# A change to a kernel

A Trainium2 kernel in raw Bass. Each change is traced through the code before it is run; then its result is given, and at the end why.

## The inputs

From the reference program:

~~~python
D_MODEL = 1024
BATCH = 1
SEQ = 256
DEPTH = 2
P_DIM = 256
D_FF = 2816
ML_HEADS = 4
ML_QK_DIM = 64
ML_V_DIM = 128
ML_CHUNK = 64
SW_Q_HEADS = 8
SW_KV_HEADS = 2
SW_HEAD_DIM = 64
WINDOW = 128
REL_BUCKETS = 32
REL_MAX_DIST = 128
EPS = 1e-6
ML_QK_W = ML_HEADS * ML_QK_DIM
ML_V_W = ML_HEADS * ML_V_DIM
SW_Q_W = SW_Q_HEADS * SW_HEAD_DIM
SW_KV_W = SW_KV_HEADS * SW_HEAD_DIM
SPLITS = (ML_QK_W, ML_QK_W, ML_V_W, ML_V_W, ML_HEADS, ML_HEADS, SW_Q_W, SW_KV_W, SW_KV_W, D_MODEL, D_MODEL)
D_IN = 2 * ML_QK_W + 2 * ML_V_W + 2 * ML_HEADS + SW_Q_W + 2 * SW_KV_W + 2 * D_MODEL
D_MIX = D_MODEL
D_CONV = D_MIX // 4
D_POOL = D_MIX // 4
D_ATTN = D_MIX // 2
N_HEADS = 4
HEAD_DIM = D_ATTN // (2 * N_HEADS)
V_DIM = 2 * HEAD_DIM
CONV_WIDTH = 31
POOL_WINDOWS = (2, 4, 8, 16)
N_POOL_GROUPS = len(POOL_WINDOWS)
POOL_GROUP_DIM = D_POOL // N_POOL_GROUPS
D_FF_2 = 256 * ((8 * D_MODEL // 3 + 255) // 256)
D_IN_2 = 2 * D_CONV + D_POOL + 3 * D_ATTN
Q_BLOCK = 128
def setup_inputs(seed=0):
    out = dict(first_inputs(seed))
    for name, value in second_inputs(seed + 1).items():
        if name != "x":
            out[name + "_2"] = value
    return out
def setup_inputs(seed=0):
    import zlib
    import numpy as np
    out = dict(_drawn_inputs(seed))
    spreads = {}
    factors = {'b_igate': 64.0,
     'q_norm': 5.946,
     'k_norm': 4.553,
     'sinks': 8.0,
     'ple_norm': 3.219,
     'ffn1_norm_2': 4.734,
     'mix_norm_2': 2.669,
     'conv_dw_bias_2': 4.148,
     'conv_ln_gain_2': 7.411,
     'conv_ln_bias_2': 7.102,
     'q_norm_2': 5.892,
     'k_norm_2': 5.709,
     'lambda_q1_2': 5.548,
     'lambda_k1_2': 3.854,
     'attn_subln_2': 5.222,
     'ffn2_norm_2': 6.426}
    for name, (base, spread) in spreads.items():
        noise = np.random.default_rng([zlib.crc32(name.encode()), seed]).standard_normal(out[name].shape)
        drawn = base * np.exp(spread * noise) if base else spread * noise
        out[name] = __import__('jax').numpy.asarray(drawn.astype(out[name].dtype))
    for name, factor in factors.items():
        out[name] = (out[name] * factor).astype(out[name].dtype)
    return out
~~~

## The kernel

This version passes the check below. Parts that the changes do not touch are left out, as marked.

~~~python
import math
from contextlib import ExitStack
import numpy as np
import concourse.bass as bass
from concourse import mybir
F32 = mybir.dt.float32
F32R = mybir.dt.float32r
BF16 = mybir.dt.bfloat16
ALU = mybir.AluOpType
ACT = mybir.ActivationFunctionType
AXX = mybir.AxisListType.X
P = 128
D = 1024
S = 256
KD = D // P
FF = 2816
NF = FF // P
EPS = 1e-6
UC = 1024
NEG = -1.0e30
RAW_SLOTS = 4
W_SLOTS = 5
# ... lines 23 to 29 stand in the diff
TO_FFN = [4, 5, 6, 7, 0, 1, 2, 3]
TO_MIX = [4, 5, 6, 7, 4, 5, 6, 7]
TO_GATE = [4, 5, 6, 7, 6, 7, 6, 7]
AFTER_GATE = [0, 2, 4, 5, 1, 3, 0, 2]
MIXED = [4, 6, 0, 2, 5, 7, 4, 6]
PLACE = [0, 1, 6, 7, 2, 3, 4, 5]
IN_X = list(range(KD))
LAST = 14
WARM_UP = (8, 5)
TAP_SLOTS = 8
def spans(items):
    out, at = {}, 0
    for name, n in items:
        out[name] = (at, at + n)
        at += n
    return out, at
def ffn_order():
    order = [("gu", 0, 0), ("gu", 1, 0), ("gu", 0, 1), ("gu", 1, 1)]
    for f in range(2, NF):
        order += [("gu", f, 0), ("gu", f, 1)]
        if f > 2:
            order.append(("o", f - 3, 0))
    return order + [("o", f, 0) for f in range(NF - 3, NF)]
SHARED = {
    "turned": "xt rt kt_p qkt_p sqt_p pt_p hbt hat mt at_p yt pair qt kt",
    "small_product": "brow gate_p win_p val_p score_p rec_p map_p val2_p pool_p",
    "evicted": "qk skv mv mo g00 g01 g10 g11 v uph zsig",
    "sigmoid": "sig sig_mo sg",
    "high": "rrow brow_out xh hh hbh hah mh pool_h yh conv_h ph",
    "sums": "gsum usum gated mul rcopy hr",
    "low": "xl hl hbl hal ml pool_l yl conv_l pl upl",
    "left": "qkT kT sqT qT kT2 pt_a aT zp",
    "squares": "ss key_a q_sq hA_sq q_sq2 k_sq2 val2_a",
    "exps": "pexp es em E mexp lam_a",
    "means": "norm_v q_v q2_v k2_v hA_v y_v",
    "heads": "sq qn kn z zn",
    "mixed": "a b m pg",
    "attention": "logit win_v pt_v prn",
    "memory": "rec_v hA Wt",
    "maps": "map_v rec2_v diff yn dT",
    "roots": "r post_r r11 key_r q_r hA_r q2_r k2_r y_r conv_r",
    "set": "cold half rb1 ones z_pad",
    "posted": "x_post x_out",
    "key_v": "key_v",
}
SEMAPHORE = {event: name for name, events in SHARED.items() for event in events.split()}
class Signals:
    def __init__(self, make):
        self.make, self.sems, self.count, self.value, self.counting = make, {}, {}, {}, True
    def sem(self, name):
        if name not in self.sems:
            self.sems[name] = self.make("s_" + name)
            self.count[name] = 0
        return self.sems[name]
    def raised(self, event, key, by):
        name = SEMAPHORE.get(event, event)
        s = self.sem(name)
        self.count[name] += by
        self.value[(event,) + key] = self.count[name]
        return s, by
    def up(self, name, *key):
        return self.raised(name, key, 1)
    def landed(self, name, *key):
        return self.raised(name, key, 16)
    def at(self, event, *key):
        s = self.sem(SEMAPHORE.get(event, event))
        return s, 1 if self.counting else self.value[(event,) + key]
    def emit(self):
        self.counting = False
        for name in self.count:
            self.count[name] = 0
class Count:
    def op(self, *args, **kw):
        return self
    matmul = transpose = activation = tensor_tensor = scalar_tensor_tensor = tensor_scalar = tensor_copy = op
    tensor_reduce = tensor_tensor_reduce = tensor_tensor_scan = reciprocal = memset = dma_start = op
    bn_stats = bn_aggr = wait_ge = then_inc = op
class Once:
    def __init__(self, eng):
        self.eng, self.passed = eng, {}
    def wait_ge(self, sem, value):
        if self.passed.get(sem.name, 0) < value:
            self.passed[sem.name] = value
            self.eng.wait_ge(sem, value)
def program(nc, d, out):
    ctx = ExitStack()
    with ctx:
# ... lines 117 to 119 left out
        up, at, landed = signals.up, signals.at, signals.landed
# ... lines 121 to 262 left out
        def tensor(pe, w):
# ... lines 264 to 530 left out
                def out(c, j):
                    unit_job(u0 + 44 + c, j, 4, WIDE[j], XTh, XTl, [(c, 0)], m_ready, c == 0, False)
# ... lines 533 to 718 left out
            def mixer2(s, i, n, m, u0):
# ... lines 720 to 787 left out
                                                stop=c == 1 and part is upl)
                    ins.then_inc(*up("pool_p", i, j))
                    empties[b] = ("dT", i, j)
                def pool_groups(b):
                    for j in range(2):
                        w.wait_ge(*at("dT", i, j))
                    w.wait_ge(*at("wg", i))
                    fill(b)
                    for g in range(4):
                        ins = pe.matmul(pb[b][64 * (g % 2):64 * (g % 2) + 64, (g // 2) * S:(g // 2 + 1) * S],
                                        wg[0:64, g, :], dT[:, g // 2, g % 2, :], start=True, stop=True)
                    ins.then_inc(*up("pool_p", i, "y"))
                    empties[b] = [("pool_l", i, c) for c in range(2)]
                groups = [(0, 4, 512, 2, 0, "z"), (4, 4, 512, 2, 2, "qn"), (8, 4, 512, 2, 0, "kn"),
                          (12, 2, 256, 4, 2, "upl"), (14, 4, 512, 2, 0, "v")]
                def job(k, t):
                    for k0, count, ncols, per, b0, emptied in groups:
                        if k0 <= k < k0 + count:
                            j = k - k0
                            unit_job(u0 + k, t, 2, (t, b0 + t, 0, ncols), XTh, XTl,
                                     [(per * j + c, c * ncols) for c in range(per)], x_ready(n), j == 0, j == count - 1)
                            empties[b0 + t] = (emptied, i, t)
                def y_ready(c, t):
                    if c < 2:
                        w.wait_ge(*at("conv_l", i))
                    elif c < 4:
                        w.wait_ge(*at("pool_l", i, c - 2))
                    else:
                        w.wait_ge(*at("yl", i, t))
                def out(k, j):
                    unit_job(u0 + k, j, 4, WIDE[j], HTh, HTl, [(OUT2[k - 18], 0)], y_ready, k == 18, False)
                job(0, 0)
                turn_x(n, 6)
                turn_x(n, 4)
                turn_x(n, 5)
                turn_x(n, 7)
                job(0, 1)
                job(1, 0)
                job(1, 1)
                job(2, 0)
                job(2, 1)
                job(3, 0)
                job(3, 1)
                job(4, 0)
                job(4, 1)
                turn_z(4)
                job(5, 0)
                job(5, 1)
                job(6, 0)
                job(6, 1)
                job(7, 0)
                job(7, 1)
                job(8, 0)
                job(8, 1)
                job(9, 0)
                job(9, 1)
                job(10, 0)
                job(10, 1)
                job(11, 0)
                job(11, 1)
                job(12, 0)
                turn_head("q", q2, 0, 5)
                job(12, 1)
                turn_head("q", q2, 1, 6)
                job(13, 0)
                job(13, 1)
                job(14, 0)
                turn_head("k", k2, 0, 7)
                turn_head("k", k2, 1, 4)
                pooled(0, 5)
                logits(0, 0, (6, 2))
                logits(0, 2, (3, 7))
                pooled(1, 4)
                logits(1, 0, (5, 6))
                pool_groups(7)
                logits(1, 2, (4, 3))
                job(14, 1)
                job(15, 0)
                job(15, 1)
                job(16, 0)
# ... lines 868 to 878 stand in the diff
                turn_maps(1, 0, 5)
                turn_normed(4)
                out(18, 3)
                out(19, 0)
                out(19, 1)
                values(1, 5)
                out(19, 2)
                out(19, 3)
                out(20, 0)
                out(20, 1)
                out(20, 2)
                turn_y(0, 6)
                out(20, 3)
                out(21, 0)
                out(21, 1)
                turn_y(1, 7)
                out(21, 2)
                out(21, 3)
                out(22, 0)
                out(22, 1)
                out(22, 2)
                out(22, 3)
                out(23, 0)
                out(23, 1)
                out(23, 2)
                out(23, 3)
                tail(u0 + 24, HTh, HTl, [6, 7], y_ready, m)
            def warm_up(k):
                zero = sbuf_s[:, 0, 0, 0:P]
                for _ in range(WARM_UP[k]):
                    pe.matmul(pb[7][:, 0:P], zero, zero, start=True, stop=True)
            w.wait_ge(*at("cold"))
            warm_up(0)
            w.wait_ge(*at("ident"))
            for c in range(2):
                turn_x(0, c)
            warm_up(1)
            for s, (kind, layer, n, m, u0) in enumerate(stages):
                if kind == "ffn":
                    ffn(s, n, m, u0)
                elif kind == "mixer1":
                    mixer1(s, layer, n, m, u0)
                elif kind == "gate":
                    gate(s, layer, n, m, u0)
                else:
                    mixer2(s, layer, n, m, u0)
        def scalar(act, w):
            in_junk = []
            def copy(o, i, scale=1.0):
                return act.activation(o, i, ACT.Copy, scale=scale)
            def split(u):
                if u >= n_units:
                    return
                w.wait_ge(*at(f"raw{u % RAW_SLOTS}", u))
                if u >= W_SLOTS:
                    w.wait_ge(*at("used", u - W_SLOTS))
                c = cols[u]
                copy(whi[u % W_SLOTS][:, 0:c], raw[u % RAW_SLOTS][:, 0:c]).then_inc(*up("hi", u))
            def split_half(u, half):
                w.wait_ge(*at(f"half_in{2 * u + half}"))
                cut = slice(half * 512, half * 512 + 512)
                copy(whi[u][:, cut], raw[u][:, cut]).then_inc(*(up("hi", u) if half else up("hi", u, "a")))
            def step(u):
                split(u + AHEAD)
            def high_x(n, c):
                dst, _ = turned_into(n, c)
                w.wait_ge(*at("gcol"))
                if n == 11:
                    w.wait_ge(*at("pcol"))
                w.wait_ge(*at("xt", n, c))
                copy(dst, pb[banks_of(n)[c]][:, 0:S], gain_of(n)[:, c:c + 1]).then_inc(*up("xh", n, c))
            def square(n, name, ss, t):
                if n == 0:
                    for part in range(3):
                        w.wait_ge(*at(f"xin{part}"))
                else:
                    w.wait_ge(*x_event(n, t, 0))
                    w.wait_ge(*x_event(n, t, 1))
                if in_junk:
                    w.wait_ge(*at("ss", *in_junk[-1]))
# ... lines 959 to 1259 left out
            def mixer2(s, i, n, m, u0):
# ... lines 1261 to 1301 left out
                def v_out(t):
                    w.wait_ge(*at("r", n))
                    w.wait_ge(*ended(u0 + 17, t))
                    scaled(v2[:, t, :], pb[t][:, :], n, t).then_inc(*up("v", i, t))
                def pool_high(c, b):
                    w.wait_ge(*at("pool_p", i, "y"))
                    copy(HTh[:, 2 + c, :], pb[b][:, c * S:(c + 1) * S], (gp0, gp1)[c]).then_inc(*up("pool_h", i, c))
# ... lines 1309 to 1315 left out
                    copy(aT[:, t, (h0 // 2) * 512:(h0 // 2 + 1) * 512], pb[b][:, :]).then_inc(*up("aT", i, t, h0))
                def value_squares(t, b):
                    w.wait_ge(*at("val2_p", i, t))
                    w.wait_ge(*at("k2_v", i, "ss"))
                    act.activation(tmp2[:, t, :], pb[b][:, :], ACT.Square).then_inc(*up("val2_a", i, t))
                def conv_out(c, b):
                    w.wait_ge(*at("pair", i, "zn"))
                    act.activation(yc[:, c, :], pb[b][:, c * S:(c + 1) * S], ACT.Silu, scale=(lg0, lg1)[c],
                                   bias=(lb0, lb1)[c]).then_inc(*up("conv_a", i, "yc", c))
                def conv_high():
                    for c in range(2):
                        w.wait_ge(*at("conv_a", i, "yc", c))
                    copy(HTh[:, 0:2, :], yc).then_inc(*up("conv_h", i))
                def high_y(t, b):
                    w.wait_ge(*at("yt", i, t))
                    copy(HTh[:, 4:8, t * P:(t + 1) * P], four(pb[b][:, :]), gs).then_inc(*up("yh", i, t))
                square_x(n, 0)
                split(u0 + 0 + AHEAD)
                high_x(n, 4)
                high_x(n, 6)
                high_x(n, 5)
                split(u0 + 2 + AHEAD)
                high_x(n, 7)
                split(u0 + 1 + AHEAD)
                square_x(n, 1)
                split(u0 + 3 + AHEAD)
                split(u0 + 4 + AHEAD)
                z_gate(0)
                z_gate(1)
                split(u0 + 5 + AHEAD)
                conv_in(4)
                tap(2)
                tap(0)
                tap(1)
                tap(3)
                split(u0 + 6 + AHEAD)
                split(u0 + 7 + AHEAD)
                tap(4)
                tap(7)
                split(u0 + 8 + AHEAD)
                tap(5)
                tap(6)
                squares("q", 0, 7, 2)
                squares("q", 1, 7, 2)
                tap(12)
                lam_exp()
                tap(15)
                tap(8)
                tap(9)
                tap(11)
                split(u0 + 9 + AHEAD)
                tap(14)
                split(u0 + 11 + AHEAD)
                split(u0 + 10 + AHEAD)
                tap(13)
                squares("k", 0, 11, 0)
                squares("k", 1, 11, 0)
                split(u0 + 12 + AHEAD)
                tap(16)
                tap(10)
                turned("q", qT2, gq, 0, 5)
                split(u0 + 14 + AHEAD)
                tap(17)
                turned("q", qT2, gq, 1, 6)
                split(u0 + 13 + AHEAD)
                up_high(0)
                up_high(1)
                split(u0 + 15 + AHEAD)
                tap(18)
                turned("k", kT2, gk, 0, 7)
                turned("k", kT2, gk, 1, 4)
                tap(19)
                tap(21)
                tap(22)
                tap(23)
                tap(20)
                tap(24)
                exp(0, 5)
                exp(0, 7)
                exp(0, 6)
                tap(26)
                tap(25)
                pool_high(1, 7)
                exp(0, 4)
                exp(0, 1)
                exp(0, 2)
                tap(29)
                exp(0, 0)
                exp(0, 3)
                tap(27)
                pool_high(0, 7)
                exp(1, 6)
                tap(28)
                exp(1, 7)
                exp(1, 0)
# ... lines 1411 to 1421 stand in the diff
                split(u0 + 16 + AHEAD)
                split(u0 + 17 + AHEAD)
                value_squares(0, 7)
                turned_maps(1, 0, 5)
                turned_maps(1, 2, 6)
                conv_out(0, 4)
                conv_out(1, 4)
                conv_high()
                value_squares(1, 5)
                split(u0 + 18 + AHEAD)
                split(u0 + 20 + AHEAD)
                high_y(0, 6)
                split(u0 + 21 + AHEAD)
                high_y(1, 7)
                split(u0 + 23 + AHEAD)
                split(u0 + 22 + AHEAD)
                split(u0 + 24 + AHEAD)
                split(u0 + 25 + AHEAD)
                first_four(m)
            act.dma_start(ident[:, :], d["ident"]).then_inc(*landed("ident"))
            act.dma_start(gcol[:, :], d["gcol"]).then_inc(*landed("gcol"))
            w.wait_ge(*at("half"))
            act.activation(warm[:, :], cst[:, 0:1], ACT.Silu).then_inc(*up("warm"))
            for c in range(4):
                high_x(0, c)
                split_half(c // 2, c % 2)
            split(2)
            for c in range(4, 8):
                high_x(0, c)
            split(3)
            for s, (kind, layer, n, m, u0) in enumerate(stages):
                if kind == "ffn":
                    ffn(s, layer, n, m, u0)
                elif kind == "mixer1":
                    mixer1(s, layer, n, m, u0)
                elif kind == "gate":
                    gate(s, layer, n, m, u0)
                else:
                    mixer2(s, layer, n, m, u0)
            ends = col(3, "ss_end", 4)
            for t in range(2):
                for h in range(2):
                    w.wait_ge(*at("x", LAST, t, h))
                    w.wait_ge(*at("ss", *in_junk[-1]))
                    in_junk.append((LAST, t, h))
                    act.activation(junk[:, 0:512], X[:, t, h * 512:(h + 1) * 512], ACT.Square, scale=1.0 / 32.0,
                                   accum_out=ends[:, 2 * t + h:2 * t + h + 1]).then_inc(*up("ss", LAST, t, h))
            r_end = col(3, "r_end", 2)
            w.wait_ge(*at("post_r", LAST, 1))
            w.wait_ge(*at("x_gain", 1, 0))
            copy(y[:, 1, 0:512], y[:, 1, 0:512], r_end[:, 1:2]).then_inc(*up("out_a"))
            w.wait_ge(*at("out_a"))
            act.dma_start(out[P:2 * P, 0:512], y[:, 1, 0:512]).then_inc(*landed("out_last"))
        def vector(dve, w):
            def split(u):
                if u >= n_units:
                    return
                w.wait_ge(*at("hi", u))
                c = cols[u]
                dve.tensor_tensor(wlo[u % W_SLOTS][:, 0:c], raw[u % RAW_SLOTS][:, 0:c],
                                  whi[u % W_SLOTS][:, 0:c].bitcast(F32), ALU.subtract).then_inc(*up("lo", u))
            def split_half(u, half):
                w.wait_ge(*(at("hi", u) if half else at("hi", u, "a")))
                cut = slice(half * 512, half * 512 + 512)
                dve.tensor_tensor(wlo[u][:, cut], raw[u][:, cut], whi[u][:, cut].bitcast(F32), ALU.subtract).then_inc(
                    *(up("lo", u) if half else up("lo", u, "a")))
            def step(u):
                split(u + AHEAD)
            def axpy(o, a, s, b, op0, op1):
                return dve.scalar_tensor_tensor(out=o, in0=a, scalar=s, in1=b, op0=op0, op1=op1)
            def low_x(n, c):
                hi, lo = turned_into(n, c)
                w.wait_ge(*at("gcol"))
                w.wait_ge(*at("xh", n, c))
                axpy(lo, pb[banks_of(n)[c]][:, 0:S], gain_of(n)[:, c:c + 1], hi.bitcast(F32), ALU.mult,
                     ALU.subtract).then_inc(*up("xl", n, c))
            def mean(ss, v, count, extra, name, *key):
                dve.tensor_scalar(v, ss, 1.0 / (count * extra * extra), EPS / (extra * extra), ALU.mult,
                                  ALU.add).then_inc(*up(name, *key))
            def mean_x(n):
# ... lines 1502 to 2020 left out
            def mixer2(s, i, n, m, u0):
# ... lines 2022 to 2051 left out
                        w.wait_ge(*at("tap_v", i, j - 1))
                        axpy(acc[:, 0, :], s0, w0, acc[:, 0, :], ALU.mult, ALU.add).then_inc(*up("tap_v", i, j))
                def head_sum(name):
                    for t in range(2):
                        w.wait_ge(*at(name + "_sq2", i, t))
                    dve.tensor_reduce(col(i, "ss_" + name, 16), tmp2.rearrange("p t (h e) -> p (t h) e", e=64), AXX,
                                      ALU.add).then_inc(*up(name + "2_v", i, "ss"))
                def head_mean(name):
                    w.wait_ge(*at(name + "2_v", i, "ss"))
                    mean(col(i, "ss_" + name, 16), col(i, "v_" + name, 16), 64, 0.125 if name == "q" else 1.0,
                         name + "2_v", i, "v")
                def head_out(name, dst, t, b):
                    rr = col(i, "r_" + name, 16)
                    w.wait_ge(*at(name + "2_r", i))
                    axpy(headed(dst[:, t, :], 8), headed(pb[b][:, :], 8), r_of(n)[:, t:t + 1],
                         rr[:, 8 * t:8 * t + 8].unsqueeze(2).to_broadcast([P, 8, 64]), ALU.mult,
                         ALU.mult).then_inc(*up(name + "n", i, t))
                def biased(t, h, c, b):
                    j = 4 * c + h
                    w.wait_ge(*at("slope"))
                    w.wait_ge(*at("map_p", i, t, h - h % 2, c))
                    dve.tensor_tensor_reduce(pr2[:, t, j, :], pb[b][:, (h % 2) * S:(h % 2 + 1) * S], slope[:, h, t, :],
                                             1.0, NEG, ALU.add, ALU.max, col(i, f"m{t}", 8)[:, j:j + 1]).then_inc(
                        *up("map_v", i, t, h, c))
                def maps_max(t):
                    for h in range(4):
                        for c in range(2):
                            w.wait_ge(*at("map_v", i, t, h, c))
                    dve.tensor_scalar(col(i, f"nm{t}", 8), col(i, f"m{t}", 8), -1.0, None, ALU.mult).then_inc(
                        *up("map_v", i, t, "n"))
                def weights_inv(t):
                    for j in range(8):
                        w.wait_ge(*at("mexp", i, t, j))
                    dve.reciprocal(col(i, f"rec{t}", 8), col(i, f"den{t}", 8)).then_inc(*up("rec2_v", i, t, "rec"))
                def weights_ratio(t):
                    rec = col(i, f"rec{t}", 8)
                    w.wait_ge(*at("rec2_v", i, t, "rec"))
                    dve.tensor_tensor(rec[:, 4:8], rec[:, 4:8], col(i, f"den{t}", 8)[:, 0:4], ALU.mult).then_inc(
                        *up("rec2_v", i, t, "ratio"))
                def weights_lam(t):
                    rec = col(i, f"rec{t}", 8)
                    w.wait_ge(*at("rec2_v", i, t, "ratio"))
                    w.wait_ge(*at("lam_v", i, "n"))
                    dve.tensor_scalar(rec[:, 4:8], rec[:, 4:8], nl, None, ALU.mult).then_inc(
                        *up("rec2_v", i, t, "lam"))
                def difference(t, h):
                    w.wait_ge(*at("rec2_v", i, t, "lam"))
                    axpy(pr2[:, t, h, :], pr2[:, t, 4 + h, :], col(i, f"rec{t}", 8)[:, 4 + h:5 + h], pr2[:, t, h, :],
                         ALU.mult, ALU.add).then_inc(*up("diff", i, t, h))
                def y_sum(t):
                    w.wait_ge(*at("val2_a", i, t))
                    dve.tensor_reduce(col(i, f"ssy{t}", 4), headed(tmp2[:, t, :], 4), AXX, ALU.add).then_inc(
                        *up("y_v", i, t, 0))
                def y_scale(t, j):
                    ss = col(i, f"ssy{t}", 4)
                    w.wait_ge(*at("y_v", i, t, j))
                    dve.tensor_tensor(ss, ss, col(i, f"rec{t}", 8)[:, 0:4], ALU.mult).then_inc(*up("y_v", i, t, j + 1))
                def y_mean(t):
                    w.wait_ge(*at("y_v", i, t, 2))
                    mean(col(i, f"ssy{t}", 4), col(i, f"vy{t}", 4), 128, 1.0 - lam0(i), "y_v", i, t, "v")
                def y_root(t):
                    rr = col(i, f"ry{t}", 4)
                    w.wait_ge(*at("y_r", i, t))
                    dve.tensor_tensor(rr, rr, col(i, f"rec{t}", 8)[:, 0:4], ALU.mult).then_inc(*up("y_v", i, t, "r"))
                def y_out(t, b):
                    w.wait_ge(*at("y_v", i, t, "r"))
                    dve.tensor_tensor(headed(y[:, t, 512:1024], 4), headed(pb[b][:, :], 4),
                                      col(i, f"ry{t}", 4).unsqueeze(2).to_broadcast([P, 4, 128]),
                                      ALU.mult).then_inc(*up("yn", i, t))
                def low_y(t, b):
                    w.wait_ge(*at("yh", i, t))
                    axpy(HTl[:, 4:8, t * P:(t + 1) * P], four(pb[b][:, :]), gs,
                         HTh[:, 4:8, t * P:(t + 1) * P].bitcast(F32), ALU.mult, ALU.subtract).then_inc(*up("yl", i, t))
                def up_low(t):
                    w.wait_ge(*at("uph", i, t))
                    axpy(upl[:, t, :], pb[2 + t][:, 0:256], r_of(n)[:, t:t + 1], uph[:, t, :].bitcast(F32), ALU.mult,
                         ALU.subtract).then_inc(*up("upl", i, t))
                def pool_mean(j, b):
                    w.wait_ge(*at("pool_p", i, j))
                    w.wait_ge(*at("rn", i))
                    dve.tensor_tensor(dT[:, j, :, :].rearrange("p g t -> p (g t)"), pb[b][0:64, :], rn[:, j, :],
                                      ALU.mult).then_inc(*up("dT", i, j))
                def pool_low(c, b):
                    w.wait_ge(*at("pool_h", i, c))
                    axpy(HTl[:, 2 + c, :], pb[b][:, c * S:(c + 1) * S], (gp0, gp1)[c], HTh[:, 2 + c, :].bitcast(F32),
                         ALU.mult, ALU.subtract).then_inc(*up("pool_l", i, c))
                def conv_stats(t, b):
                    w.wait_ge(*at("pair", i, "acc"))
                    dve.bn_stats(stats[:, 6 * t:6 * t + 6], pb[b][:, t * S:(t + 1) * S]).then_inc(
                        *up("conv_v", i, "stats", t))
                def conv_mean(t):
                    w.wait_ge(*at("conv_v", i, "stats", t))
                    dve.bn_aggr(mean_var[:, 2 * t:2 * t + 2], stats[:, 6 * t:6 * t + 6]).then_inc(
                        *up("conv_v", i, "mv", t))
                def conv_var():
                    w.wait_ge(*at("conv_v", i, "mv", 0))
                    w.wait_ge(*at("conv_v", i, "mv", 1))
                    dve.tensor_scalar(col(i, "v_conv", 2), mean_var.rearrange("p (t j) -> p t j", j=2)[:, :, 1], 1.0,
                                      EPS, ALU.mult, ALU.add).then_inc(*up("conv_v", i, "v"))
                def conv_norm(t, b):
                    w.wait_ge(*at("conv_r", i))
                    dve.tensor_scalar(z[:, t, :], pb[b][:, t * S:(t + 1) * S], mean_var[:, 2 * t:2 * t + 1],
                                      col(i, "r_conv", 2)[:, t:t + 1], ALU.subtract, ALU.mult).then_inc(
                        *up("zn", i, t))
                def conv_low():
                    w.wait_ge(*at("conv_h", i))
                    dve.tensor_tensor(HTl[:, 0:2, :], yc, HTh[:, 0:2, :].bitcast(F32), ALU.subtract).then_inc(
                        *up("conv_l", i))
                low_x(n, 4)
                split(u0 + 0 + AHEAD)
                low_x(n, 5)
                lam_mul()
                low_x(n, 6)
                split(u0 + 2 + AHEAD)
                mean_x(n)
                low_x(n, 7)
                split(u0 + 1 + AHEAD)
                split(u0 + 4 + AHEAD)
                split(u0 + 3 + AHEAD)
                z_out(1)
                z_out(0)
                lam_sum()
                split(u0 + 5 + AHEAD)
                tap(0)
                tap(1)
                tap(2)
                tap(3)
                tap(4)
                tap(5)
                tap(6)
                tap(7)
                split(u0 + 6 + AHEAD)
                tap(8)
                tap(9)
                tap(10)
                tap(11)
                split(u0 + 7 + AHEAD)
                head_sum("q")
                head_mean("q")
                tap(12)
                tap(13)
                tap(14)
                split(u0 + 8 + AHEAD)
                tap(15)
                split(u0 + 9 + AHEAD)
                head_out("q", q2, 0, 2)
                head_out("q", q2, 1, 3)
                split(u0 + 10 + AHEAD)
                lam_sub()
                tap(16)
                head_sum("k")
                head_mean("k")
                lam_out()
                tap(17)
                split(u0 + 11 + AHEAD)
                tap(18)
                tap(19)
                tap(20)
                tap(21)
                head_out("k", k2, 0, 0)
                head_out("k", k2, 1, 1)
                up_low(0)
                up_low(1)
                split(u0 + 13 + AHEAD)
                tap(22)
                pool_mean(0, 5)
                biased(0, 0, 1, 2)
                biased(0, 1, 1, 2)
                biased(0, 0, 0, 6)
                biased(0, 2, 1, 7)
                biased(0, 3, 0, 3)
                biased(0, 1, 0, 6)
                biased(0, 2, 0, 3)
                biased(0, 3, 1, 7)
                maps_max(0)
                pool_mean(1, 4)
                tap(23)
                split(u0 + 14 + AHEAD)
                tap(24)
                split(u0 + 12 + AHEAD)
                tap(25)
                biased(1, 2, 1, 3)
                biased(1, 3, 1, 3)
                biased(1, 2, 0, 4)
                biased(1, 1, 0, 5)
                biased(1, 0, 1, 6)
                biased(1, 1, 1, 6)
                biased(1, 0, 0, 5)
                weights_inv(0)
                biased(1, 3, 0, 4)
                weights_ratio(0)
# ... lines 2243 to 2261 stand in the diff
                conv_mean(0)
                conv_mean(1)
                difference(1, 0)
                conv_var()
                difference(1, 1)
                difference(1, 3)
                difference(1, 2)
                conv_norm(0, 4)
                conv_norm(1, 4)
                split(u0 + 16 + AHEAD)
                y_sum(0)
                split(u0 + 17 + AHEAD)
                y_scale(0, 0)
                y_scale(0, 1)
                y_mean(0)
                split(u0 + 19 + AHEAD)
                conv_low()
                y_sum(1)
                y_root(0)
                y_scale(1, 0)
                y_scale(1, 1)
                y_out(0, 7)
                y_mean(1)
                split(u0 + 18 + AHEAD)
                y_root(1)
                y_out(1, 5)
                low_y(0, 6)
                split(u0 + 20 + AHEAD)
                low_y(1, 7)
                split(u0 + 21 + AHEAD)
                split(u0 + 23 + AHEAD)
                split(u0 + 22 + AHEAD)
                split(u0 + 24 + AHEAD)
                split(u0 + 25 + AHEAD)
                into_x(u0 + 25, [1.0, 1.0], m)
            for c in range(4):
                low_x(0, c)
                split_half(c // 2, c % 2)
            split(2)
            for c in range(4, 8):
                low_x(0, c)
            split(3)
            for s, (kind, layer, n, m, u0) in enumerate(stages):
                if kind == "ffn":
                    if n == 8:
                        w.wait_ge(*at("postc"))
                        w.wait_ge(*at("gcol"))
                        dve.tensor_tensor(pcol[:, :], gcol[:, 11 * KD:12 * KD], postc[:, :], ALU.mult).then_inc(
                            *up("pcol"))
                    ffn(s, layer, n, m, u0)
                elif kind == "mixer1":
                    mixer1(s, layer, n, m, u0)
                elif kind == "gate":
                    gate(s, layer, n, m, u0)
                else:
                    mixer2(s, layer, n, m, u0)
        def gpsimd(pool, w):
            before = []
            def one(event, *key):
                if before:
                    w.wait_ge(*at(*before[-1]))
                before.append((event,) + key)
                return up(event, *key)
            def load(name, dst, src, *key):
                pool.dma_start(dst, src).then_inc(*landed(name, *key))
            def root(v, r, n, after, name, *key):
                w.wait_ge(*at(*after))
                w.wait_ge(*at("half"))
                done = one(name, *key)
                pool.tensor_tensor(r, v, cst[:, 0:1].to_broadcast([P, n]), ALU.pow).then_inc(*done)
            def norm_root(n):
                layer = layer_of(n)
                if n == 11:
                    root(col(3, "v_post", 2), col(3, "r_post11", 2), 2, ("norm_v", n, "post"), "post_r", n)
                    root(col(3, "v11", 2), col(3, "r11x", 2), 2, ("norm_v", n), "r11", n)
                    done = one("r", n)
                    pool.tensor_tensor(r_of(n), col(3, "r_post11", 2), col(3, "r11x", 2), ALU.mult).then_inc(*done)
                else:
                    root(col(layer, f"v{n}", 2), r_of(n), 2, ("norm_v", n), "r", n)
            def small_inputs1(i):
# ... lines 2342 to 2506 left out
        for engine in (tensor, scalar, vector, gpsimd, sync):
# ... lines 2508 to 2556 left out
def layout(a):
# ... lines 2558 to 2593 left out
    for i in range(2):
# ... lines 2595 to 2601 left out
        group(a["w_out_2"][i].reshape(KD, P, D)[OUT2].reshape(D, D), 1)
# ... lines 2603 to 2654 left out
~~~

## The check

Each version is built for the chip and then run in the instruction-level simulator with its race detector on. The run must end, and the outputs must be finite and agree with the reference within bounds. A version can fail by a data race, a semaphore race, a deadlock, NaN or inf, wrong values, a read of memory that it has not written, or a refusal by the build. The simulator fills memory that was never written with NaN and refuses most reads of bytes that still belong to an earlier tile.

## Change 1, to the kernel above

~~~diff
--- before.py
+++ after.py
@@ -23,7 +23,7 @@
 H_SLOTS = 8
 LAST_H = [(NF - 2) % H_SLOTS, (NF - 1) % H_SLOTS]
 AHEAD = W_SLOTS - 2
-OUT2 = [2, 3, 0, 1, 4, 5, 6, 7]
+OUT2 = [3, 2, 0, 1, 4, 5, 6, 7]
 BC1 = [("oln", 512), ("sink", 8), ("gb", 8)]
 BC2 = [("post", 1024), ("lam", 256)]
 AT_FIRST = [0, 1, 2, 3, 0, 1, 2, 3]
@@ -868,11 +868,11 @@
                 job(16, 1)
                 job(17, 0)
                 job(17, 1)
+                out(18, 0)
+                out(18, 1)
                 turn_maps(0, 2, 6)
                 turn_maps(0, 0, 5)
                 turn_conv(4)
-                out(18, 0)
-                out(18, 1)
                 out(18, 2)
                 values(0, 7)
                 turn_maps(1, 2, 6)
@@ -1411,11 +1411,11 @@
                 tap(30)
                 exp(1, 4)
                 exp(1, 1)
+                v_out(0)
                 exp(1, 2)
                 exp(1, 3)
+                v_out(1)
                 exp(1, 5)
-                v_out(0)
-                v_out(1)
                 turned_maps(0, 2, 6)
                 turned_maps(0, 0, 5)
                 split(u0 + 19 + AHEAD)
@@ -2243,19 +2243,19 @@
                 maps_max(1)
                 weights_lam(0)
                 split(u0 + 15 + AHEAD)
+                pool_low(1, 7)
                 tap(26)
                 difference(0, 1)
                 tap(27)
                 difference(0, 3)
                 tap(28)
-                pool_low(0, 7)
                 tap(29)
                 difference(0, 2)
                 difference(0, 0)
                 weights_inv(1)
                 tap(30)
                 weights_ratio(1)
-                pool_low(1, 7)
+                pool_low(0, 7)
                 weights_lam(1)
                 conv_stats(0, 4)
                 conv_stats(1, 4)
~~~

### Trace

1. The hunks, in order.
 - `OUT2` begins 3, 2 instead of 2, 3. It is used by `layout` for the row blocks of `w_out_2` and by `out` for the HT chunk.
 - Tensor: `out(18, 0)` and `out(18, 1)` move ahead of `turn_maps(0, 2, 6)`, `turn_maps(0, 0, 5)` and `turn_conv(4)`. They touch the `WIDE` banks and HTh/HTl chunk 3.
 - Scalar: `v_out(0)` and `v_out(1)` move up among the exps. They read banks 0 and 1, write v2 and raise "evicted".
 - Vector: `pool_low(1, 7)` moves up before `tap(26)`, and `pool_low(0, 7)` moves down to the old place of the other. Both read bank 7, write HTl 3 and 2, and raise "low".

2. Do weights and activations still pair? `layout` reorders with `a["w_out_2"][i].reshape(KD, P, D)[OUT2]`, and `out` passes `(OUT2[k - 18], 0)`. Unit 18 now carries block 3 against chunk 3, and unit 19 carries block 2 against chunk 2. Units 20 and 21 keep 0 and 1. `tail` names 6 and 7, whose entries did not move. The contraction sum is only reordered, so the values pair.

3. Does each out unit wait for its chunk? `y_ready(3, t)` waits on `at("pool_l", i, 1)`. `pool_low(1)` raises it after waiting on `pool_h 1`, so HTh 3 is complete as well. `out(19)` waits on `pool_l 0`. The raising code assigns counts in program order, so with base L, `pool_l 1` becomes L+1 and `pool_l 0` becomes L+2. No printed "low" event lies between them, and vector is the raiser of both. The wait values follow the new order.

4. Can the earlier `out(18, 0)` deadlock? Its weights are u0+18 = u0+15+AHEAD, with AHEAD = 3. Scalar splits them before `tap(18)`, waiting for `used(u0+13)`. Vector splits them immediately before `pool_low(1, 7)`. Before that, vector needs logits, exps of t = 0 and lam values, all fed by work ahead of `out(18, 0)`. No printed wait there needs the moved `turn_maps`. The bodies of `unit_job` and `WIDE` are left out; if its targets are banks 0 and 1, `empties` leads to `("v", i, t)`.

5. Are those v events reachable? `v_out(0)` waits for `ended(u0 + 17, 0)`, and `v_out(1)` for `ended(u0 + 17, 1)`. `job(17, 0)` and `job(17, 1)` precede `out(18, 0)`. The weight splits for u0+17 stand at `split(u0+14+AHEAD)`, earlier on both engines. Scalar then resumes `exp(1, 2)`, `exp(1, 3)` and `exp(1, 5)`. `weights_inv(1)` waits for them without closing a cycle. v2 is first used later, by `values(0, 7)`.

6. Does delaying `pool_l 0` trap the next use of bank 7? `pool_groups(7)` records both `pool_l` events in `empties[7]`, so `values(0, 7)` must wait for L+1 and L+2. Vector reaches `pool_low(0, 7)` after differences of t = 0, taps, `weights_inv(1)` and `weights_ratio(1)`. None of these printed lines waits for `values(0, 7)`. `out(18, 2)` uses chunk 3 and needs no `pool_l 0`. `difference(1, *)`, needed by the later maps, follows `pool_low(0, 7)` without a tensor wait. No cycle appears.

7. Are bank 7 readers kept apart? Scalar runs `pool_high(1, 7)` early and `pool_high(0, 7)` after `tap(27)`. Formerly the first vector read waited on `pool_h 0`, after both. Now `pool_low(1, 7)` waits only on `pool_h 1`, so one engine may read columns 256:512 while the other reads 0:256. The Trainium skill's PSUM page says simultaneous ScalarE and VectorE reads of one bank and quadrant collide, even in disjoint columns. This is a real hardware exposure.

8. Does anything else order that pair? `weights_inv(0)` waits for all eight exps of t = 0, the last being `exp(0, 3)`. Scalar then has `tap(27)` and `pool_high(0, 7)`. Vector still has `biased(1, 3, 0, 4)`, three small operations and a weight split before `pool_low(1, 7)`. That makes actual overlap unlikely, but no printed semaphore forbids it. The accesses are two reads, with no byte changed, so no data dependence is broken. The check's treatment of unordered read pairs is not shown.

9. Do the moved reads have their bytes? `pool_groups` completes before either `pool_high`. Each `pool_low(c)` reads the same bank columns and HTh chunk 2 + c, guarded by `pool_h c`. Both chunks are written before use. Operands and shapes are unchanged.

10. Values, counts and progress hold. The riskiest access is `pool_low(1, 7)` beside `pool_high(0, 7)`: its data closes on `at("pool_h", i, c)`, but bank exclusion does not. The exposure is a read pair separated by likely timing, so a pass is favoured, with a bank conflict as the principal alternative.

Verdict before the run: it passes the check (chance of passing: 66 in 100).

### Result

The version failed with a data race.

~~~text
PsumBankConflict: PSUM bank conflict (core 0): DVE READ(pb7) and the earlier Activation READ(pb7) both use PSUM bank 7, partitions 0-31, and nothing orders them: the earlier instruction is Activation instruction #1004 and engine DVE is only synchronized with Activation instructions through #1002.
Prior Instruction I-19151 : ACT Activation out=[dt.float32r@HTh_set+512:[[2048, 128], [1, 256]]] in=[dt.float32@pb7_set:[[512, 128], [1, 256]], 0, dt.float32@hcol_set+7:[[22, 128], [1, 1]], 0] func=ActivationFunctionType.Copy  update:S[s_high]++1
Current Instruction I-15181 : DVE TensorScalarPtr wait:S[s_high]>=223 out=[dt.float32r@HTl_set+768:[[2048, 128], [1, 256]]] in=[dt.float32@pb7_set+256:[[512, 128], [1, 256]], dt.float32@hcol_set+8:[[22, 128], [1, 1]], dt.float32@HTh_set+768:[[2048, 128], [1, 256]]] op0=AluOpType.mult reverse0=False op1=AluOpType.subtract reverse1=False apply_transpose=False is_tensor_scalar_addr=False is_scalar_tensor_tensor=True is_tensor_tensor_scan=False negate_second_output=False  update:S[s_low]++1
~~~

## Trying a fix

Steps 7 and 8 found this: `pool_low(1, 7)` is I-15181, waiting for `s_high` 223, and `pool_high(0, 7)` is Activation #1004, while DVE is synchronized only through #1002. The repair must make the first bank 7 read on vector wait for both `pool_h` events, keeping its new place.

~~~diff
--- before.py
+++ after.py
@@ -2133,5 +2133,6 @@
                                       ALU.mult).then_inc(*up("dT", i, j))
                 def pool_low(c, b):
-                    w.wait_ge(*at("pool_h", i, c))
+                    for k in range(2):
+                        w.wait_ge(*at("pool_h", i, k))
                     axpy(HTl[:, 2 + c, :], pb[b][:, c * S:(c + 1) * S], (gp0, gp1)[c], HTh[:, 2 + c, :].bitcast(F32),
                          ALU.mult, ALU.subtract).then_inc(*up("pool_l", i, c))
~~~

Both scalar reads of bank 7 now complete before either vector read starts. The new wait could close a cycle, but scalar reaches `pool_high(0, 7)` through the t = 0 exps and `tap(27)`, whose printed vector feeders stand before `pool_low(1, 7)`. The later `values(0, 7)` still waits for both `pool_l` events. The left-out `WIDE`, `tap` and `unit_job` could hide a second conflict around the moved `out` and `v_out` calls, which is the main remaining risk. Chance of passing: 88 in 100.

The patched version passed the check.

The pass confirms that ordering both vector reads of bank 7 after both scalar reads cures the fault, and no second fault shows in the check; the patched version was not run on a chip. It gives up the freedom to run `pool_low(1, 7)`, and the vector work behind it, before or beside `pool_high(0, 7)`, while every moved line stays. Waiting on `at("pool_h", i, 0)` alone would likely serve too, since "high" rises in scalar's order.

## Why change 1 failed

The Trainium skill's PSUM page gives the rule: two engines may not use one bank and quadrant together, reads included. Before the change `pool_low(0, 7)` came first. Its wait on `pool_h 0` covered both scalar reads, because scalar issues `pool_high(1, 7)` earlier and both events share "high". A chip would be harmed if the reads overlapped, with an error and mostly wrong data; the overlap itself was not run.

The trace in hindsight. Step 7 found the exact pair and the rule. Step 8 then discounted it. It correctly established that "no printed semaphore forbids it", yet went on with "The accesses are two reads, with no byte changed, so no data dependence is broken" and left the matter at the check's treatment being "not shown". It is true that the check's failure list names "a data race" without mentioning read pairs. The PSUM page does mention them, and that was reason to expect a refusal. The same page says that colliding readers mostly get wrong data, so unchanged bytes in the bank are no defence.

Step 8 also let estimated timing stand in for an order. A few vector operations between `weights_inv(0)` and `pool_low(1, 7)` do not wait for `pool_high(0, 7)`. Step 10 repeated the error by favouring a pass on "likely timing". The printed waits, the order of scalar calls and the PSUM page's rule made the failure the better forecast.

The recounts in steps 3 to 5, including AHEAD = 3 and `used(u0+13)`, hold. Step 6 is likely wrong that `difference(1, *)` follows `pool_low(0, 7)` "without a tensor wait". `conv_stats(0, 4)` and `conv_stats(1, 4)` stand between them and wait for `at("pair", i, "acc")`, an event of the semaphore "turned", which `turn_conv(4)` on tensor presumably raises. That call still stands before `out(18, 2)` and `values(0, 7)`, so the conclusion that there is no cycle is not upset, and the patched version ran to its end.

To carry over. When two evacuations of one PSUM bank are reordered on one engine, check that each is still ordered, before or after, against every access of another engine to the same bank and quadrant, disjoint columns included. Neither short timing nor the fact that both accesses are reads replaces that order.
